# A change to a kernel

A Trainium2 kernel in Tile for eight cores. Each change is traced through the code before it is run; then its result is given, and at the end why.

## The inputs

From the reference program:

~~~python
D_MODEL = 1024
BATCH = 1
SEQ = 256
DEPTH = 2
HEAD_DIM = D_MODEL // 8
DILATED_CONFIGS = ((128, 1), (512, 4), (2048, 16))
N_GROUPS = len(DILATED_CONFIGS)
N_SLOT_HEADS = 4
N_ATTN_HEADS = N_GROUPS * N_SLOT_HEADS
QKV_WIDTH = 3 * N_ATTN_HEADS * HEAD_DIM
ATTN_WIDTH = N_SLOT_HEADS * HEAD_DIM
N_MEM = 256
N_MEM_HEADS = 4
MEM_WIDTH = N_MEM_HEADS * HEAD_DIM
N_FOURIER_GROUPS = 4
FOURIER_GROUP_DIM = HEAD_DIM
FOURIER_WIDTH = N_FOURIER_GROUPS * FOURIER_GROUP_DIM
MIX_WIDTH = ATTN_WIDTH + MEM_WIDTH
D_FF = ((8 * D_MODEL // 3 + 255) // 256) * 256
N_EXPERTS = 8
TOP_K = 2
D_FF_EXPERT = 7 * D_MODEL // 2
ALPHA = (2.0 * DEPTH) ** 0.25
BETA = (8.0 * DEPTH) ** -0.25
LN_EPS = 1e-5
NEG_INF = -1e30
N_EVEN = (DEPTH + 1) // 2
N_ODD = DEPTH // 2
kernel_name = "hybrid_dilated_fourier_memory_moe_encoder"
~~~

The reference program's inputs, by name, type and shape, before any split over the cores:

~~~text
x: bfloat16 [1, 256, 1024]
mem: bfloat16 [1, 256, 1024]
a_w_in: bfloat16 [1, 1024, 5120]
a_w_mem_kv: bfloat16 [1, 1024, 1024]
a_w_out: bfloat16 [1, 1024, 1024]
a_ln1_g: bfloat16 [1, 1024]
a_ln1_b: bfloat16 [1, 1024]
a_ffn_gate: bfloat16 [1, 1024, 2816]
a_ffn_up: bfloat16 [1, 1024, 2816]
a_ffn_down: bfloat16 [1, 2816, 1024]
a_ln2_g: bfloat16 [1, 1024]
a_ln2_b: bfloat16 [1, 1024]
b_w_in: bfloat16 [1, 1024, 1024]
b_fourier_g: bfloat16 [1, 4, 128]
b_w_mem_kv: bfloat16 [1, 1024, 1024]
b_w_out: bfloat16 [1, 1024, 1024]
b_ln1_g: bfloat16 [1, 1024]
b_ln1_b: bfloat16 [1, 1024]
b_router_w: bfloat16 [1, 1024, 8]
b_router_b: bfloat16 [1, 8]
b_moe_gate: bfloat16 [1, 8, 1024, 3584]
b_moe_up: bfloat16 [1, 8, 1024, 3584]
b_moe_down: bfloat16 [1, 8, 3584, 1024]
b_ln2_g: bfloat16 [1, 1024]
b_ln2_b: bfloat16 [1, 1024]
~~~

## The kernel

This version passes the check below. Parts that the changes do not touch are left out, as marked.

~~~python
import numpy as np
import concourse.bass as bass
from concourse import mybir
F32 = mybir.dt.float32
BF = mybir.dt.bfloat16
I32 = mybir.dt.int32
ALU = mybir.AluOpType
AF = mybir.ActivationFunctionType
AX = mybir.AxisListType
GROUPS = [list(range(8))]
ALL = ("core_a", "core_b", "hbm")
ALPHA = float(4.0 ** 0.25)
EPS = 1e-5
BIG = 1e34
def input_shard_spec():
    return {
        "a_ffn_gate": (None, None, ALL),
        "a_ffn_up": (None, None, ALL),
        "a_ffn_down": (None, ALL, None),
        "b_w_in": (None, None, ALL),
        "b_w_mem_kv": (None, None, ALL),
        "b_w_out": (None, ALL, None),
        "b_moe_gate": (None, ("core_a", "core_b"), None, "hbm"),
        "b_moe_up": (None, ("core_a", "core_b"), None, "hbm"),
        "b_moe_down": (None, ("core_a", "core_b"), "hbm", None),
    }
def _bf16(a):
    import ml_dtypes
    return np.ascontiguousarray(a).astype(ml_dtypes.bfloat16)
def _constants():
    p = np.arange(128)
    ident = np.eye(128, dtype=np.float32)
    ang = 2 * np.pi * np.outer(p, p) / 128
    cd = np.cos(ang) / np.sqrt(128.0)
    sd = np.sin(ang) / np.sqrt(128.0)
    common = np.concatenate([ident, cd, sd], axis=1)
    dil = ((64, 1), (64, 4), (64, 16))
    q = np.arange(256)
    core_b = np.zeros((8, 128, 512), np.float32)
    core_f = np.zeros((8, 128, 26), np.float32)
    slopes = np.exp2(-(np.arange(1, 13, dtype=np.float32) * np.float32(8.0 / 12)))
    for c in range(8):
        if c < 6:
            g, a = c // 2, c % 2
            side, d = dil[g]
            diff = q[None, :] - q[:, None]
            ok = (diff % d == 0) & (np.abs(diff) <= side * d)
            dm = np.where(ok, np.abs(diff), BIG)
            for h in range(2):
                sl = -slopes[g * 4 + 2 * a + h]
                hi = np.float32(_bf16(np.array([sl]))[0])
                core_f[c, :, h] = hi
                core_f[c, :, 20 + h] = sl - hi
            rel = [a, 2 + a, 4 + a]
        else:
            dm = np.zeros((256, 256))
            rel = [c]
        core_b[c, :, 0:512] = dm.reshape(2, 128, 256).transpose(1, 0, 2).reshape(128, 512)
        core_f[c, :, 2:10] = -1e30
        for r in rel:
            core_f[c, :, 2 + r] = 0.0
        core_f[c, 0:8, 10:18] = np.eye(8)
        core_f[c, c // 2 * 2, 18] = 1.0
        core_f[c, c // 2 * 2 + 1, 19] = 1.0
        core_f[c, :, 22] = p
        core_f[c, :, 23] = p + 128
        core_f[c, :, 24 + c // 4] = 1.0 if c >= 4 else np.sqrt(128.0) / 16.0
    odd = 2 * np.pi * np.outer(p, 2 * p + 1) / 256
    dft = np.concatenate([np.cos(odd), np.sin(odd)], axis=1) / np.sqrt(128.0)
    dist = np.concatenate([_bf16(core_b), core_f.view(_bf16(ident).dtype)], axis=2)
    return _bf16(common), np.ascontiguousarray(dist), _bf16(dft)
def kernel(tc, ins, outs):
    nc = tc.nc
    common_np, dist_np, dft_np = _constants()
    cst_common = nc.inline_tensor(common_np, name="cst_common")
    cst_dist = nc.inline_tensor(dist_np, name="cst_dist")
    cst_dft = nc.inline_tensor(dft_np, name="cst_dft")
    V, A, P, S, G = nc.vector, nc.scalar, nc.tensor, nc.sync, nc.gpsimd
    from contextlib import ExitStack
    with ExitStack() as es:
        ET = mybir.EngineType
        es.enter_context(tc.manual_schedule(engines={ET.SP, ET.Activation, ET.PE, ET.DVE}))
        keep = es.enter_context(tc.sbuf_pool(name="keep", bufs=1))
        psp = es.enter_context(tc.psum_pool(name="psp", bufs=4))
        def pbig(dt=F32):
            return psp.tile([128, 512 if dt == F32 else 1024], dt, tag="big", name="pbig")
        def ph(dt=F32):
            return psp.tile([128, 512 if dt == F32 else 1024], dt, tag="h", name="ph", bufs=3)
        warm_bank = [psp.tile([128, 512], F32, tag="w", name="warm", bufs=1)]
        zb = keep.tile([128, 512], BF, name="zb")
        V.memset(zb[:], 0.0)
        def warm(n):
            for _ in range(n):
                P.matmul(warm_bank[0][:], lhsT=zb[:, 0:128], rhs=zb[:], start=True, stop=True)
        cmn = keep.tile([128, 384], BF, name="cmn")
        cb = keep.tile([128, 564], BF, name="cb")
        cft = keep.tile([128, 256], BF, name="cft")
        cf = cb[:, 512:564].bitcast(F32)
        ident = cmn[:, 0:128]
        cd = cmn[:, 128:256]
        sd = cmn[:, 256:384]
        tri = keep.tile([128, 128], BF, name="tri")[:]
        iota_f = keep.tile([128, 256], BF, name="iota_f")[:]
        alphaI = keep.tile([128, 128], F32, name="alphaI")[:]
        BLK, XO = 24576, 6 * 24576 + 16384
        arena = es.enter_context(tc.sbuf_pool(name="arena", bufs=1))
        cur = {}
        def at(region, shape, dt, name):
            n = int(np.prod(shape[1:])) * (2 if dt == BF else 4)
            o = cur.get(region, region)
            cur[region] = o + (n + 31) // 32 * 32
            return arena.tile(shape, dt, name=name, offset=o)
        wg = [arena.tile([128, 8, 512], BF, name=f"wg{j}", offset=j * BLK) for j in range(4)]
        wu = [arena.tile([128, 8, 512], BF, name=f"wu{j}", offset=j * BLK + 8192) for j in range(4)]
        wd = [arena.tile([128, 4, 1024], BF, name=f"wd{j}", offset=j * BLK + 16384) for j in range(4)]
        R4, R5, R6, RX = 4 * BLK, 5 * BLK, 6 * BLK, XO + 8192
        xr = at(R4, [128, 2, 1024], BF, "xr")
        mr = at(R4, [128, 2, 1024], BF, "mr")
        wq = at(R4, [128, 8, 256], BF, "wq")
        wk = at(R4, [128, 8, 256], BF, "wk")
        wv = at(R4, [128, 8, 256], BF, "wv")
        wo = at(R5, [128, 2, 1024], BF, "wo")
        w2kv = at(R5, [128, 8, 128], BF, "w2kv")
        gr = at(R6, [18, 512], BF, "gr")
        fg = at(R6, [128, 8, 352], BF, "fg")
        fu = at(R6, [128, 8, 352], BF, "fu")
        fd = at(RX, [128, 3, 1024], BF, "fd")
        xin = ins["x"][0].rearrange("(t p) d -> p t d", p=128)
        S.dma_start(out=xr[:, 0, :], in_=xin[:, 0, :])
        S.dma_start(out=cmn[:, 0:128], in_=cst_common[:, 0:128])
        S.dma_start(out=xr[:, 1, :], in_=xin[:, 1, :])
        S.dma_start(out=mr[:], in_=ins["mem"][0].rearrange("(t p) d -> p t d", p=128))
        V.memset(gr[:], 0.0)
        G.iota(iota_f, pattern=[[1, 256]], base=0, channel_multiplier=0, allow_small_or_imprecise_dtypes=True)
        pid = nc.partition_id()
        ismem = nc.snap((pid + 2) // 8, min_val=0, max_val=1)
        par = nc.snap(pid % 2, min_val=0, max_val=1)
        grp = nc.snap(pid % 4, min_val=0, max_val=3)
        gb = keep.tile([128, 72], F32, name="gb")
        mean = keep.tile([128, 128], BF, name="mean")[:]
        xres = keep.tile([128, 8, 32], F32, name="xres")
        kvs = keep.tile([128, 256], BF, name="kvs")
        gsc = keep.tile([128, 2], F32, name="gsc")
        v2 = keep.tile([128, 2, 128], BF, name="v2")
        w2in = at(XO, [128, 8, 128], BF, "w2in")
        w2out = at(XO, [128, 1024], BF, "w2out")
        kvx = at(XO, [128, 8, 256], BF, "kvx")
        rw = keep.tile([128, 2, 32], BF, name="rw")
        rwf = keep.tile([128, 8, 8], F32, name="rwf")
        src = [keep.tile([128, 8, 4, 32], BF, name=f"src{k}") for k in range(2)]
        recv = [keep.tile([128, 8, 128], BF, name=f"recv{k}") for k in range(2)]
        evs = [keep.tile([128, 4, 256], BF, name=f"every{k}") for k in range(2)]
        every = [evs[b // 4][:, b % 4, :] for b in range(8)]
        lgx = keep.tile([8, 8, 32], F32, name="lgx")
        lgs = keep.tile([8, 32], F32, name="lgs")
        lgc = keep.tile([8, 1], F32, name="lgc")
        pay = [keep.tile([128, 4, 32], BF, name=f"pay{k}") for k in range(2)]
        zt = [keep.tile([128, 4, 32], F32, name=f"zt{k}") for k in range(2)]
        sq = [keep.tile([128, 4, 32], F32, name=f"sq{k}") for k in range(2)]
        zq = [[keep.tile([128, 4, 32], BF, name=f"zq{k}{q}") for q in range(2)] for k in range(2)]
        ms = keep.tile([128, 64], F32, name="ms")
        dgl = keep.tile([128, 8, 128], BF, name="dgl")
        tm = keep.tile([128, 64], F32, name="tm")
        onesb = keep.tile([128, 128], BF, name="onesb")
        epsc = keep.tile([128, 1], F32, name="epsc")
        SYNC = mybir.DependencyInfo(mybir.DependencyClass.Sync, mybir.DependencyReason.DATA)
        queue = []
        def pump(us, after):
            while queue and us > 0.3:
                if us < 0.6 and len(queue[0]) == 3:
                    queue[0:1] = queue[0][2]
                us -= queue[0][0]
                for d in queue.pop(0)[1]():
                    if after is not None:
                        tc.add_manual_dep(d.ins, after.ins.name, SYNC, reason="pace")
        def rsqrt(o, i):
            A.activation(out=o, in_=i, func=AF.Ln, bias=epsc[:, 0:1], scale=1.0)
            return A.activation(out=o, in_=o, func=AF.Exp, scale=-0.5)
        def table(silu):
            A.preload_act_table_set("silu_and_others" if silu else "natural_log_exp_and_others")
        table(False)
        def copy(eng, o, i):
            return A.activation(out=o, in_=i, func=AF.Copy) if eng is A else V.tensor_copy(o, i)
        def a2a():
            with tc.collective(replica_groups=GROUPS, shared_outs=[t[:] for t in recv], sems=2) as cc:
                incs = [cc.remote_dma_broadcast_einops(
                    recv[k][:], src[k][:].rearrange("p s b t -> p s (b t)"), remote_sem=cc.sems[k],
                    rearrange="R p S f -> S p R f") for k in range(2)]
                for k in range(2):
                    cc.wait_inc(cc.sems[k], incs[k], acquire=[recv[k][:]])
        def ag(dst, s, pat="R p f -> S p R f"):
            with tc.collective(replica_groups=GROUPS, shared_outs=[dst], sems=1) as cc:
                (sem,) = cc.sems
                inc = cc.remote_dma_broadcast_einops(dst, s, remote_sem=sem, repeat=pat)
                cc.wait_inc(sem, inc, acquire=[dst])
        def agx(*ahead):
            pairs = [(d[:], s_[:], "R p f -> S p R f") for d, s_ in ahead]
            pairs += [(evs[k][:].rearrange("p b (r t) -> p b r t", r=8), pay[k][:], "R p b t -> S p b R t")
                      for k in range(2)]
            outs_ = [d[:] for d, s_ in ahead] + [t[:] for t in evs]
            with tc.collective(replica_groups=GROUPS, shared_outs=outs_, sems=len(pairs)) as cc:
                incs = [cc.remote_dma_broadcast_einops(d, s_, remote_sem=cc.sems[i], repeat=pat)
                        for i, (d, s_, pat) in enumerate(pairs)]
                for i, inc in enumerate(incs):
                    cc.wait_inc(cc.sems[i], inc, acquire=[outs_[i]])
        rows = lambda w: w.rearrange("(h p c) f -> p h c f", p=128, c=4)
        cols = lambda ap, b: ap.rearrange("p (h f c) -> p h c f", f=128, c=4)[:, b // 4, b % 4, :]
        xflat = xres[:].rearrange("p b t -> p (b t)")
        def residual():
            ps = [pbig(), pbig()]
            for k in range(2):
                P.matmul(ps[k][:, 0:128], lhsT=alphaI, rhs=xflat[:, k * 128:(k + 1) * 128], start=True, stop=False,
                         skip_group_check=True)
            return ps
        def layernorm(ps, gi, bi, n=(0, 0, 0), router=False, last=False):
            z = [p[:, 0:128].rearrange("p (b t) -> p b t", b=4) for p in ps]
            pm = ph()
            flat = lambda ap: ap.rearrange("p b t -> p (b t)")
            for k in range(2):
                for r in range(8):
                    P.matmul(ps[k][:, 0:128], lhsT=ident, rhs=recv[k][:, r, :], start=False, stop=r == 7,
                             skip_group_check=True)
                A.activation(out=flat(zq[k][1][:]), in_=ps[k][:, 0:128], func=AF.Square)
                i = A.activation(out=flat(zq[k][0][:]), in_=ps[k][:, 0:128], func=AF.Copy)
            pump(n[0], i)
            for k in range(2):
                for q in (1, 0):
                    for b in range(4):
                        P.matmul(pm[:, q * 32:(q + 1) * 32], lhsT=mean, rhs=zq[k][q][:, b, :],
                                 start=k == 0 and q == 1 and b == 0, stop=k == 1 and b == 3, skip_group_check=True)
            i = V.tensor_copy(ms[:, 0:32], pm[:, 0:32])
            pump(n[1], i)
            bc = lambda ap: ap.unsqueeze(1).to_broadcast([128, 4, 32])
            bg = lambda k, i: gb[:, i * 8 + 4 * k:i * 8 + 4 * k + 4].unsqueeze(2).to_broadcast([128, 4, 32])
            V.tensor_tensor(out=tm[:, 0:32], in0=ms[:, 0:32], in1=ms[:, 0:32], op=ALU.mult)
            V.tensor_tensor(out=zt[0][:], in0=z[0], in1=bc(ms[:, 0:32]), op=ALU.subtract)
            i = V.tensor_tensor(out=tm[:, 32:64], in0=pm[:, 32:64], in1=tm[:, 0:32], op=ALU.subtract)
            pump(n[2], i)
            warm(4 if router else 7 if last else 0)
            rsqrt(tm[:, 0:32], tm[:, 32:64])
            V.tensor_tensor(out=zt[1][:], in0=z[1], in1=bc(ms[:, 0:32]), op=ALU.subtract)
            for k in range(2):
                V.tensor_tensor(out=sq[k][:], in0=zt[k][:], in1=bg(k, gi), op=ALU.mult)
            if router:
                psm = ph()
                for b in range(8):
                    P.matmul(psm[0:8, 32:64], lhsT=rwf[:, b, :], rhs=sq[b // 4][:, b % 4, :], start=b == 0, stop=b == 7)
            for k in range(2):
                V.tensor_tensor(out=zt[k][:], in0=sq[k][:], in1=bc(tm[:, 0:32]), op=ALU.mult)
            if router:
                V.tensor_tensor(out=lgs[:], in0=psm[0:8, 32:64], in1=tm[0:8, 0:32], op=ALU.mult)
            for k in range(2):
                i = V.tensor_tensor(out=pay[k][:], in0=zt[k][:], in1=bg(k, bi), op=ALU.add)
                if router and k == 0:
                    V.tensor_scalar(out=lgs[:], in0=lgs[:], scalar1=lgc[:, 0:1], scalar2=None, op0=ALU.add)
            if not last:
                for k in range(2):
                    V.tensor_tensor(out=xres[:, 4 * k:4 * k + 4, :], in0=zt[k][:], in1=bg(k, bi), op=ALU.add)
            return i
        def evac_y(j, ps):
            return copy(V if j % 2 == 0 else A,
                        src[j // 2][:, :, 2 * j % 4:2 * j % 4 + 2, :].rearrange("p s b t -> p b s t"),
                        ps[:].rearrange("p (b s t) -> p b s t", b=2, s=8))
        win = rows(ins["a_w_in"][0])
        wmk = ins["a_w_mem_kv"][0].rearrange("(p c) f -> p c f", p=128)
        own = lambda t, lo, hi: t[bass.ds(pid, 1), :, lo:hi].rearrange("o p f -> (o p) f")
        def either(t, a, b, between):
            i1 = [S.dma_start(out=t[:, 4 * h:4 * h + 4, :], in_=a[:, h], cond=pid < 6, bounds_check="skip_entire_dma")
                  for h in range(2)]
            between()
            i2 = S.dma_start(out=t, in_=b, cond=pid >= 6, bounds_check="skip_entire_dma")
            for i in i1:
                tc.declare_no_dep(i2.ins, i.ins, reason="only one of the two runs")
            return i1
        def reads(mm, load):
            for i in load:
                tc.add_manual_dep(mm.ins, i.ins.name, SYNC, reason="either load")
        for h in range(2):
            S.dma_start(out=wq[:, 4 * h:4 * h + 4, :], in_=win[:, h, :, bass.ds(pid * 256 + ismem * 3072, 256)])
        wk_a = either(wk[:], win[:, :, :, bass.ds(pid * 256 + 1536, 256)], wmk[:, :, bass.ds(par * 256, 256)],
                      lambda: S.dma_start(out=cb[:], in_=own(cst_dist, 0, 564)))
        wv_a = either(wv[:], win[:, :, :, bass.ds(pid * 256 + 3072, 256)], wmk[:, :, bass.ds(par * 256 + 512, 256)],
                      lambda: S.dma_start(out=wo[:], in_=ins["a_w_out"][
                          0, bass.ds(par * 256 + ismem * 512, 256), :].rearrange("(c p) d -> p c d", p=128)))
        V.memset(mean, 1.0 / 1024.0)
        V.memset(onesb[:], 1.0)
        V.memset(epsc[:], EPS)
        mg, mu = [[rows(ins[k][0, x]) for x in range(2)]
                  for k in ("b_moe_gate", "b_moe_up")]
        md = [ins["b_moe_down"][0, x].rearrange("(c p) d -> p c d", p=128) for x in range(2)]
        wkv = ins["b_w_mem_kv"][0].rearrange("(p c) f -> p c f", p=128)
        w2i = rows(ins["b_w_in"][0])
        def dma(out, in_, us):
            return us, lambda: [S.dma_start(out=out, in_=in_)]
        def halves(t, w):
            return [dma(t[:, 4 * h:4 * h + 4], w[:, h], 1.1) for h in range(2)]
        for i, k in enumerate(("a_ln1_g", "a_ln1_b", "a_ln2_g", "a_ln2_b", "b_ln1_g", "b_ln1_b", "b_ln2_g",
                               "b_ln2_b")):
            G.dma_start(out=gr[i * 2:(i + 1) * 2, :], in_=ins[k][0].rearrange("(c f) -> c f", f=512))
        G.dma_start(out=gr[16:17, 0:8], in_=ins["b_router_b"][:, :])
        G.dma_start(out=gr[17:18, 0:128], in_=ins["b_fourier_g"][0, bass.ds(grp, 1), :])
        queue += halves(fg, rows(ins["a_ffn_gate"][0]))
        queue += halves(fu, rows(ins["a_ffn_up"][0]))
        queue += [dma(w2kv[:, c:c + 4, :], wkv[:, c:c + 4, :], 0.4) for c in (0, 4)]
        queue += [dma(fd[:, i, :], ins["a_ffn_down"][0, i * 128:i * 128 + 128, :], 0.8) for i in range(2)]
        queue += [dma(fd[0:96, 2, :], ins["a_ffn_down"][0, 256:352, :], 0.6)]
        queue += [dma(cmn[:, 128:384], cst_common[:, 128:384], 0.2), dma(cft[:], cst_dft[:, :], 0.2)]
        queue += [dma(w2in[:, 4 * h:4 * h + 4], w2i[:, h], 0.4) for h in range(2)]
        queue += [dma(w2out[:], ins["b_w_out"][0], 0.75)]
        queue.append(dma(rw[:], ins["b_router_w"][0].rearrange("(h p c) e -> p h (c e)", h=2, c=4), 0.1))
        def block(j):
            q = []
            def whole(parts):
                q.append((0.8, lambda: [S.dma_start(out=o, in_=i) for o, i in parts(2)],
                          [(0.4, lambda k=k: [S.dma_start(out=o, in_=i) for o, i in parts(1)[k:k + 1]])
                           for k in range(2)]))
            for h in (2 * j, 2 * j + 1):
                o, i = h % 7 * 256, h % 2 * 256
                for t, w in ((wg, mg), (wu, mu)):
                    for k in range(2):
                        whole(lambda n, t=t, w=w, k=k, h=h, o=o, i=i: [
                            (t[j][:, 4 * k + c:4 * k + c + 2 * n, i:i + 256], w[h // 7][:, k, c:c + 2 * n, o:o + 256])
                            for c in range(0, 4, 2 * n)])
                if j < 6:
                    for f in (2 * h, 2 * h + 1):
                        whole(lambda n, f=f: [
                            (wd[j][:, f % 4, k:k + n * 512], md[f // 14][:, f % 14, k:k + n * 512])
                            for k in range(0, 1024, n * 512)])
            return q
        for j in range(4):
            queue += block(j)
        pump(5.2, None)
        warm(8)
        xmT = at(R5, [128, 2, 8, 256], BF, "xmT")
        def transposed(i, r):
            for t in range(2):
                for k in range(2):
                    pt = pbig(BF)
                    for c in range(4):
                        P.transpose(pt[:, c * 128:(c + 1) * 128], r[4 * k + c][:, t, :], ident)
                    copy(A if k else V, xmT[:, i, 4 * k:4 * k + 4, t * 128:(t + 1) * 128],
                         pt[:, 0:512].rearrange("p (c f) -> p c f", c=4))
        transposed(0, [xr[:].rearrange("p t (h f c) -> p t h c f", h=2, c=4)[:, :, b // 4, b % 4] for b in range(8)])
        warm(2)
        transposed(1, [mr[:].rearrange("p t (f c) -> p c t f", c=8)[:, c] for c in range(8)])
        V.tensor_scalar(out=alphaI, in0=ident, scalar1=ALPHA, scalar2=None, op0=ALU.mult)
        qT = at(R5, [128, 2, 256], BF, "qT")
        kT = at(R5, [128, 2, 256], BF, "kT")
# ... lines 349 to 356 left out
        for h in range(2):
            for i, c in ((0, h), (1, 20 + h)):
                V.tensor_scalar(out=dg[:, h, i, :], in0=ident, scalar1=cf[:, c:c + 1], scalar2=None, op0=ALU.mult)
        xkv = lambda c, lo, n: xmT[:, bass.ds(ismem, 1), c, lo:lo + n].rearrange("p o f -> p (o f)")
        for h in range(2):
            pk = ph()
            for c in range(8):
                reads(P.matmul(pk[:, 0:256], lhsT=wk[:, c, h * 128:(h + 1) * 128], rhs=xkv(c, 0, 256),
                               start=c == 0, stop=c == 7), wk_a)
            copy(V, kT[:, h, :], pk[:, 0:256])
        sc = [pbig() for _ in range(2)]
        for t in range(2):
            for h in range(2):
                for i in range(2):
                    P.matmul(sc[t][:, h * 256:(h + 1) * 256], lhsT=dg[:, h, i, :], rhs=cb[:, t * 256:(t + 1) * 256],
                             start=h == 0 and i == 0, stop=False, skip_group_check=True)
        pr = at(R5, [128, 2, 2, 256], BF, "pr")
        ml = at(R6, [128, 8], F32, "ml")
        nm = at(R6, [128, 4], F32, "nm")
        last = None
        for t in range(2):
            for h in range(2):
                P.matmul(sc[t][:, h * 256:(h + 1) * 256], lhsT=qT[:, h, t * 128:(t + 1) * 128], rhs=kT[:, h, :],
                         start=False, stop=True, skip_group_check=True)
            V.tensor_reduce(out=ml[:, t * 2:t * 2 + 2], in_=sc[t][:].rearrange("p (h k) -> p h k", h=2), axis=AX.X,
                            op=ALU.max)
            V.tensor_scalar(out=nm[:, t * 2:t * 2 + 2], in0=ml[:, t * 2:t * 2 + 2], scalar1=-1.0, scalar2=None,
                            op0=ALU.mult)
            for h in range(2):
                k = t * 2 + h
                last, prev = A.activation(out=pr[:, t, h, :], in_=sc[t][:, h * 256:(h + 1) * 256], func=AF.Exp,
                                    bias=nm[:, k:k + 1], scale=1.0, accum_out=ml[:, 4 + k:5 + k]), last
        V.tensor_copy(xres[:], xmT[:, 0, :, bass.ds(pid * 32, 32)])
        pv = ph()
        for t in range(2):
            for c in range(8):
                reads(P.matmul(pv[:, t * 256:(t + 1) * 256], lhsT=xkv(c, t * 128, 128), rhs=wv[:, c, :],
                               start=c == 0, stop=c == 7), wv_a)
        copy(A, vv[:].rearrange("p t f -> p (t f)"), pv[:])
        mlx = at(R6, [128, 8, 8], F32, "mlx")
# ... lines 397 to 399 left out
        for t in range(2):
            pt = ph(BF)
            for h in range(2):
                for kc in range(2):
                    o = (h * 2 + kc) * 128
                    P.transpose(pt[:, o:o + 128], pr[:, t, h, kc * 128:(kc + 1) * 128], ident)
            copy(V, prT[:, t].rearrange("p h k q -> p (h k q)"), pt[:, 0:512])
        po = pbig()
# ... lines 408 to 414 left out
        for c in range(4):
            P.transpose(pt[:, c * 18:c * 18 + 18], gr[:].rearrange("v (f c) -> v c f", c=4)[:, c, :], ident[0:18, 0:18])
        P.transpose(pt[:, 72:90], gr[:, 0:128], ident[0:18, 0:18])
        copy(A, gb[:, 0:64].rearrange("p (v c) -> p c v", c=4),
             pt[:, 0:72].rearrange("p (c v) -> p c v", c=4)[:, :, 0:16])
        copy(A, gb[:, 64:66], pt[:, 88:90])
        warm(6)
        mm = at(R6, [128, 8, 4], F32, "mm")
        V.tensor_tensor(out=mm[:], in0=mlx[:, :, 0:4], in1=cf[:, 2:10].unsqueeze(2).to_broadcast([128, 8, 4]),
                        op=ALU.add)
        mx = at(R6, [128, 4], F32, "mx")
        V.tensor_reduce(out=mx[:], in_=mm[:].rearrange("p r k -> p k r"), axis=AX.X, op=ALU.max)
        ee = at(R6, [128, 9, 4], F32, "ee")
        V.tensor_tensor(out=ee[:, 0:8, :], in0=mm[:], in1=mx[:].unsqueeze(1).to_broadcast([128, 8, 4]),
                        op=ALU.subtract)
        V.tensor_tensor(out=ee[:, 8, :], in0=ml[:, 0:4], in1=mx[:], op=ALU.subtract)
        A.activation(out=ee[:].rearrange("p r k -> p (r k)"), in_=ee[:].rearrange("p r k -> p (r k)"), func=AF.Exp)
        V.tensor_tensor(out=mm[:], in0=ee[:, 0:8, :], in1=mlx[:, :, 4:8], op=ALU.mult)
        V.tensor_reduce(out=mx[:], in_=mm[:].rearrange("p r k -> p k r"), axis=AX.X, op=ALU.add)
        V.reciprocal(mx[:], mx[:])
        hw = at(R6, [128, 4], F32, "hw")
        last = V.tensor_tensor(out=hw[:], in0=ee[:, 8, :], in1=mx[:], op=ALU.mult)
        pump(2.9, last)
        ob = at(R5, [128, 4, 128], BF, "ob")
        pt = ph(BF)
        for t in range(2):
            V.tensor_tensor(out=ob[:, 2 * t:2 * t + 2, :], in0=po[:, t * 256:(t + 1) * 256].rearrange("p (h d) -> p h d", h=2),
                            in1=hw[:, 2 * t:2 * t + 2].unsqueeze(2).to_broadcast([128, 2, 128]), op=ALU.mult)
            for h in range(2):
                o = h * 256 + t * 128
                P.transpose(pt[:, o:o + 128], ob[:, t * 2 + h, :], ident)
        oT = at(R6, [128, 2, 256], BF, "oT")
        copy(V, oT[:].rearrange("p h q -> p (h q)"), pt[:, 0:512])
        warm(1)
        for j in range(4):
            py = pbig()
            for i in range(2):
                for h in range(2):
                    b = 2 * j + i
                    P.matmul(py[:, i * 256:(i + 1) * 256], lhsT=cols(wo[:, h, :], b), rhs=oT[:, h, :],
                             start=h == 0, stop=h == 1)
            last = evac_y(j, py)
# ... lines 457 to 471 left out
        for f in range(3):
# ... lines 473 to 480 left out
            pump((3.2, 1.6, 1.6)[f], last)
            V.tensor_tensor(out=ha[0:m, f, :], in0=hs[0:m, f, :], in1=pg[0:m, 256:512], op=ALU.mult)
        pys = [pbig() for _ in range(4)]
        for part in ((0, 1), (2,)):
# ... lines 485 to 497 left out
        for t in range(2):
            P.transpose(pt[:, t * 128:(t + 1) * 128],
                        kvx[:, bass.ds(grp + 4, 1), t * 128:(t + 1) * 128].rearrange("p o m -> p (o m)"), ident)
        A.activation(out=v2[:].rearrange("p t f -> p (t f)"), in_=pt[:, 0:256], func=AF.Copy, scale=cf[:, 25:26])
        V.tensor_tensor(out=gsc[:, 0:1], in0=gb[:, 65:66], in1=cf[:, 24:25], op=ALU.mult)
        V.tensor_scalar(out=gsc[:, 1:2], in0=gsc[:, 0:1], scalar1=-1.0, scalar2=None, op0=ALU.mult)
        V.tensor_scalar(out=tri, in0=iota_f[:, 0:128], scalar1=cf[:, 22:23], scalar2=None, op0=ALU.is_gt)
        V.tensor_copy(rwf[:].rearrange("p b e -> p (b e)"), rw[:].rearrange("p h f -> p (h f)"))
        ps = residual()
        pc = ph()
        for b in range(8):
            P.matmul(pc[0:8, 0:1], lhsT=rwf[:, b, :], rhs=gb[:, 40 + b:41 + b], start=b == 0, stop=b == 7)
        V.tensor_tensor(out=lgc[:], in0=pc[0:8, 0:1], in1=gb[0:8, 64:65], op=ALU.add)
        last = layernorm(ps, 2, 3, n=(0.8, 0, 0.4))
        pump(4.8, last)
# ... lines 513 to 516 left out
        for j in (4, 5, 6):
            wg.append(arena.tile([128, 8, 512], BF, name=f"wg{j}", offset=j * BLK))
            wu.append(arena.tile([128, 8, 512], BF, name=f"wu{j}", offset=j * BLK + 8192))
            if j < 6:
                wd.append(arena.tile([128, 4, 1024], BF, name=f"wd{j}", offset=j * BLK + 16384))
# ... lines 522 to 535 left out
        for t in range(2):
            P.matmul(ps2[:, t * 256:(t + 1) * 256], lhsT=q2T[:, t * 128:(t + 1) * 128],
                     rhs=kvx[:, bass.ds(grp, 1), :].rearrange("p o m -> p (o m)"), start=True, stop=True)
        bs = at(RX, [128, 2, 6], F32, "bs")
        mv = at(RX, [128, 2, 2], F32, "mv")
# ... lines 541 to 550 left out
        rsqrt(rs[:], mv[:, :, 1])
        V.tensor_reduce(out=m2[:], in_=ps2[:].rearrange("p (t m) -> p t m", t=2), axis=AX.X, op=ALU.max)
        last = V.tensor_scalar(out=m2[:], in0=m2[:], scalar1=-1.0, scalar2=None, op0=ALU.mult)
        pump(1.6, last)
        for t in range(2):
            A.activation(out=p2e[:, t, :], in_=ps2[:, t * 256:(t + 1) * 256], func=AF.Exp, bias=m2[:, t:t + 1],
                         scale=1.0, accum_out=l2[:, t:t + 1])
            V.tensor_scalar(out=un[:, t, :], in0=pu[t][:, 0:128], scalar1=mv[:, t, 0:1], scalar2=rs[:, t:t + 1],
                            op0=ALU.subtract, op1=ALU.mult)
        V.tensor_tensor(out=us[:, 0, :], in0=un[:, 0, :], in1=un[:, 1, :], op=ALU.add)
        V.tensor_tensor(out=us[:, 1, :], in0=un[:, 0, :], in1=un[:, 1, :], op=ALU.subtract)
        p1 = ph()
        for t in range(2):
# ... lines 564 to 566 left out
        for t in range(2):
            last = V.tensor_scalar(out=p2n[:, t, :], in0=p2e[:, t, :], scalar1=l2[:, t:t + 1], scalar2=None,
                                   op0=ALU.mult)
        pump(0.8, last)
        tt = at(RX, [128, 2, 128, 2], BF, "tt")
# ... lines 572 to 577 left out
        for t in range(2):
            for kc in range(2):
                o = kc * 256 + t * 128
                P.transpose(pt[:, o:o + 128], p2n[:, t, kc * 128:(kc + 1) * 128], ident)
        p2T = at(RX, [128, 2, 256], BF, "p2T")
        copy(V, p2T[:].rearrange("p k q -> p (k q)"), pt[:, 0:512])
# ... lines 584 to 609 left out
        psn = psp.tile([128, 512], F32, tag="w", name="psn", bufs=1)
# ... lines 611 to 613 left out
        for t in range(2):
            P.matmul(psm[:, t * 10:(t + 1) * 10], lhsT=lgx[:, t * 4:(t + 1) * 4, :].rearrange("p r t -> p (r t)"),
                     rhs=cf[0:8, 10:20], start=True, stop=True)
        lg = psm[:, 0:20].rearrange("p (t e) -> p t e", t=2)
        mx8 = at(RX, [128, 2, 8], F32, "mx8")
        for t in range(2):
            V.max(out=mx8[:, t, :], in_=psm[:, t * 10:t * 10 + 8])
        mk = at(RX, [128, 2, 2], F32, "mk")
        mkb = at(RX, [128, 2, 2], BF, "mkb")
# ... lines 623 to 626 left out
        def tokens_first(k, t):
            pt = pbig(BF)
            for b in range(4):
                P.transpose(pt[:, b * 128:(b + 1) * 128], every[4 * k + b][:, t * 128:(t + 1) * 128], ident)
            pts.append(pt)
        for t in range(2):
# ... lines 633 to 644 left out
        ni = at(RX, [128, 2], I32, "ni")
        V.tensor_scalar(out=ni[:], in0=psn[:, 4:6], scalar1=1.0, scalar2=None, op0=ALU.max)
        copy(A, x3[0][:, 512:1024], pts[2][:, 0:512])
        sel = [at(RX, [128, 2, 256], BF, f"sel{x}") for x in range(2)]
        def select(x):
            for t in range(2):
                V.tensor_scalar(out=sel[x][:, t, :], in0=iota_f, scalar1=pos[:, 2 * t + x:2 * t + x + 1],
                                scalar2=mk[:, t, x:x + 1], op0=ALU.is_equal, op1=ALU.mult)
        SHP, REG = {}, {}
        ONE = {eng: eng.to_reg(1) for eng in (P, A, V)}
        PAIR = {eng: (eng.to_reg(256), eng.to_reg(2)) for eng in (A, V)}
        KINDS = {P: (0, 1, 2), A: (0, 2, 4), V: (0, 2, 4)}
        def size(x, i):
            for eng in (P, A, V):
                if i == 0:
                    REG[eng, x] = eng.value_load(ni[0:1, x:x + 1])
                k = KINDS[eng][i]
                n = REG[eng, x] if i == 0 else (REG[eng, x] - 1) // 128 * ((0, 128, 256, 512, 1024)[k] - 1) + 1
                SHP[eng, x, k] = eng.shape_register(3 * x + i)
                u = ONE[eng]
                pair = PAIR[eng] if i == 0 and eng is not P else (u, u)
                eng.move_shape([SHP[eng, x, k]], [[(u, n), pair, (u, u), (u, u)]])
        on = lambda eng, x, ap, k=0: ap.shape_from_register(SHP[eng, x, k])
        select(0)
        copy(A, x3[1][:, 512:1024], pts[3][:, 0:512])
# ... lines 670 to 672 left out
        xes = [[p[:, i, :] for p in ps_ for i in range(2)] for ps_ in xep]
        two = lambda ap: ap.rearrange("p (i f) -> p i f", i=2)
        def gather(x):
            pxs = [pbig() for _ in range(4)]
            for half, t in ((0, 0), (0, 1), (1, 0), (1, 1)):
                for b in range(4 * half, 4 * half + 4):
                    P.matmul(on(P, x, pxs[b // 2][:, b % 2 * 256:b % 2 * 256 + 256]),
                             lhsT=x3[t][:, b * 128:(b + 1) * 128], rhs=on(P, x, sel[x][:, t, :]),
                             start=t == 0 and b % 2 == 0, stop=t == 1, skip_group_check=True)
            for j in range(4):
                eng = A if j % 2 else V
                copy(eng, on(eng, x, xep[x][j]), on(eng, x, two(pxs[j][:])))
        gather(0)
        dd = at(RX, [128, 2, 3], F32, "dd")
        V.tensor_tensor(out=dd[:, :, 0:1], in0=mx8[:, :, 1:2], in1=mx8[:, :, 0:1], op=ALU.subtract)
        V.tensor_tensor(out=dd[:, :, 1:3], in0=lg[:, :, 8:10], in1=mx8[:, :, 0:1].to_broadcast([128, 2, 2]),
                        op=ALU.subtract)
        A.activation(out=dd[:].rearrange("p t e -> p (t e)"), in_=dd[:].rearrange("p t e -> p (t e)"), func=AF.Exp)
        table(True)
        select(1)
        gp = [psp.tile([128, 512], F32, tag="w", name="gp0", bufs=1), ph()]
# ... lines 694 to 702 left out
        def gates():
            V.tensor_scalar(out=rc[:], in0=dd[:, :, 0], scalar1=1.0, scalar2=None, op0=ALU.add)
            V.reciprocal(rc[:], rc[:])
            V.tensor_tensor(out=dd[:, :, 1:3], in0=dd[:, :, 1:3], in1=mk[:], op=ALU.mult)
            for i in range(2):
                G.tensor_copy(rb[:, i], mk[:, :, i:i + 1].to_broadcast([128, 2, 128]))
            V.tensor_tensor(out=we[:], in0=dd[:, :, 1:3], in1=rc[:].unsqueeze(2).to_broadcast([128, 2, 2]), op=ALU.mult)
            for i in range(2):
                G.tensor_copy(rb[:, 2 + i], we[:, :, i:i + 1].to_broadcast([128, 2, 128]))
        def scatter_weights(x, bank):
# ... lines 713 to 716 left out
            for t in range(2):
                P.matmul(bank[:, 256 + t * 128:384 + t * 128], lhsT=g[:, t, :], rhs=ident, start=False, stop=True,
                         skip_group_check=True)
            copy(A, ppw[:], bank[:])
            for s in range(2):
                G.tensor_scalar(out=swT[x][:, s, :], in0=ppw[:, 0:256], scalar1=cf[:, 22 + s:23 + s], scalar2=None,
                                op0=ALU.is_equal)
                G.tensor_tensor(out=swT[x][:, s, :], in0=swT[x][:, s, :], in1=ppw[:, 256:512], op=ALU.mult)
        yp = []
        def down(fs, j):
            for f in fs:
                w, x = wd[f // 4][:, f % 4, :], f // 14
                for b in (2 * j, 2 * j + 1):
                    P.matmul(on(P, x, yp[j][:, (b % 2) * 256:(b % 2) * 256 + 256]),
                             lhsT=w[:, b * 128:(b + 1) * 128], rhs=on(P, x, act[(f // 2) % 3][:, f % 2, :]),
                             start=f % 14 == 0 and b % 2 == 0, stop=f % 14 == 13, skip_group_check=True)
        yT = every
        def evac_yT(x, j):
            eng = A if j % 2 else V
            copy(eng, on(eng, x, evs[j // 2][:, j % 2 * 2:j % 2 * 2 + 2, :]), on(eng, x, two(yp[j][:])))
        def transpose_y(b, s, o):
            if s == 0:
                P.transpose(o, yT[b][:, 0:128], ident)
            else:
                P.matmul(on(P, 0, o, 1), lhsT=yT[b][:, 128:256], rhs=on(P, 0, ident, 1), start=True, stop=True,
                         is_transpose=True)
        yt = []
        def transposes_B():
            yt.extend([pbig() for _ in range(4)])
            for b in range(8):
                for s in range(2):
                    o, r = yt[b // 2][:, s * 256 + b % 2 * 128:s * 256 + b % 2 * 128 + 128], ident
                    if s == 1:
                        o, r = on(P, 1, o, 1), on(P, 1, r, 1)
                    P.matmul(o, lhsT=yT[b][:, s * 128:s * 128 + 128], rhs=r, start=b % 2 == 0 and s == 0, stop=False,
                             skip_group_check=True)
        def down_slots(f, js):
            for j in js:
                for s in range(2):
                    o, r = yt[j][:, s * 256:s * 256 + 256], wd[f // 4][:, f % 4, j * 256:(j + 1) * 256]
                    if s == 1:
                        o, r = on(P, 1, o, 2), on(P, 1, r, 2)
                    P.matmul(o, lhsT=act[(f // 2) % 3][:, f % 2, s * 128:s * 128 + 128], rhs=r, start=False,
                             stop=f == 27, skip_group_check=True)
        def evac_slots(js):
            for j in js:
                eng = A if j % 2 else V
                copy(eng, yy[1][:, 0, j * 256:(j + 1) * 256], yt[j][:, 0:256])
                copy(eng, on(eng, 1, yy[1][:, 1, j * 256:(j + 1) * 256], 2), on(eng, 1, yt[j][:, 256:512], 2))
        yy = [xe[:].rearrange("p b f -> p (b f)").rearrange("p (t f) -> p t f", t=2)]
        def scatter(x, j, py):
            for i in range(2):
                b = 2 * j + i
                for s in range(2):
                    o, r = py[:, i * 256:(i + 1) * 256], swT[x][:, s, :]
                    if s == 1:
                        o, r = on(P, x, o, 2), on(P, x, r, 2)
                    P.matmul(o, lhsT=cols(yy[x][:, s, :], b), rhs=r, start=x == 0 and i == 0 and s == 0,
                             stop=x == 1 and s == 1, skip_group_check=True)
        def transposes_A():
            for s, bank in ((0, gp[1]), (1, up[1])):
                pt = bank[:].bitcast(BF)
                for b in range(8):
                    transpose_y(b, s, pt[:, b * 128:(b + 1) * 128])
                if s == 0:
                    copy(V, yy[0][:, 0, 0:512], pt[:, 0:512])
                    copy(A, yy[0][:, 0, 512:1024], pt[:, 512:1024])
                else:
                    copy(A, on(A, 0, yy[0][:, 1, :], 4), on(A, 0, pt, 4))
        IDLE = P.shape_register(8)
        for it in range(14):
# ... lines 788 to 828 left out
            if it == 2:
                wd.append(arena.tile([128, 4, 1024], BF, name="wd6", offset=0))
# ... lines 831 to 835 left out
            if it == 6:
                yyB = arena.tile([128, 2, 1024], BF, name="yyB", offset=BLK)
# ... lines 838 to 855 left out
        for j, py in enumerate((gp[0], up[0], gp[1], up[1])):
# ... lines 857 to 861 left out
        warm_bank[0] = psp.tile([128, 512], F32, tag="w", name="warm2", bufs=1)
        g7b = arena.tile([128, 8, 32], BF, name="g7b", offset=2 * BLK + 4096)
        brow = [arena.tile([32, 512], BF, name=f"brow{k}", offset=2 * BLK + 4608 + k * 1024) for k in range(2)]
# ... lines 865 to 891 left out
        def centre(k):
            V.tensor_tensor(out=pay[k][:], in0=ps[k][:, 0:128].rearrange("p (b t) -> p b t", b=4),
                            in1=ms[:, 0:32].unsqueeze(1).to_broadcast([128, 4, 32]), op=ALU.subtract)
        V.tensor_copy(tm[0:32, 1:3], st[0:32, 0:2])
        centre(0)
        V.scalar_tensor_tensor(out=rs, in0=tm[0:32, 1:2], scalar=tm[0:32, 1:2], in1=tm[0:32, 2:3],
                               op0=ALU.mult, op1=ALU.subtract)
# ... lines 899 to 901 left out
        fin = [arena.tile([32, 512], BF, name=f"fin{k}", offset=2 * BLK + k * 1024) for k in range(2)]
        allf = [arena.tile([32, 8, 512], BF, name=f"allf{k}", offset=BLK + k * 8192) for k in range(2)]
# ... lines 904 to 921 left out
~~~

## The check

Each version is built for the chip and then run in the instruction-level simulator with its race detector on. The run must end, and the outputs must be finite and agree with the reference within bounds. A version can fail by a data race, a semaphore race, a deadlock, NaN or inf, wrong values, a read of memory that it has not written, or a refusal by the build. The simulator fills memory that was never written with NaN and refuses most reads of bytes that still belong to an earlier tile. Tile gives a tile its slot at its first write; tiles of one tag take their slots in the order in which the code first writes them, while other ready work may be reordered; a deadlock over slots is found when the kernel is built.

## Change 1, to the kernel above

~~~diff
--- before.py
+++ after.py
@@ -34,18 +34,12 @@
     cd = np.cos(ang) / np.sqrt(128.0)
     sd = np.sin(ang) / np.sqrt(128.0)
     common = np.concatenate([ident, cd, sd], axis=1)
-    dil = ((64, 1), (64, 4), (64, 16))
-    q = np.arange(256)
-    core_b = np.zeros((8, 128, 512), np.float32)
-    core_f = np.zeros((8, 128, 26), np.float32)
+    core_f = np.zeros((8, 128, 27), np.float32)
     slopes = np.exp2(-(np.arange(1, 13, dtype=np.float32) * np.float32(8.0 / 12)))
     for c in range(8):
         if c < 6:
             g, a = c // 2, c % 2
-            side, d = dil[g]
-            diff = q[None, :] - q[:, None]
-            ok = (diff % d == 0) & (np.abs(diff) <= side * d)
-            dm = np.where(ok, np.abs(diff), BIG)
+            core_f[c, :, 26] = 4 ** g
             for h in range(2):
                 sl = -slopes[g * 4 + 2 * a + h]
                 hi = np.float32(_bf16(np.array([sl]))[0])
@@ -53,9 +47,8 @@
                 core_f[c, :, 20 + h] = sl - hi
             rel = [a, 2 + a, 4 + a]
         else:
-            dm = np.zeros((256, 256))
+            core_f[c, :, 26] = 1.0
             rel = [c]
-        core_b[c, :, 0:512] = dm.reshape(2, 128, 256).transpose(1, 0, 2).reshape(128, 512)
         core_f[c, :, 2:10] = -1e30
         for r in rel:
             core_f[c, :, 2 + r] = 0.0
@@ -67,13 +60,12 @@
         core_f[c, :, 24 + c // 4] = 1.0 if c >= 4 else np.sqrt(128.0) / 16.0
     odd = 2 * np.pi * np.outer(p, 2 * p + 1) / 256
     dft = np.concatenate([np.cos(odd), np.sin(odd)], axis=1) / np.sqrt(128.0)
-    dist = np.concatenate([_bf16(core_b), core_f.view(_bf16(ident).dtype)], axis=2)
-    return _bf16(common), np.ascontiguousarray(dist), _bf16(dft)
+    return _bf16(common), core_f, _bf16(dft)
 def kernel(tc, ins, outs):
     nc = tc.nc
-    common_np, dist_np, dft_np = _constants()
+    common_np, core_np, dft_np = _constants()
     cst_common = nc.inline_tensor(common_np, name="cst_common")
-    cst_dist = nc.inline_tensor(dist_np, name="cst_dist")
+    cst_core = nc.inline_tensor(core_np, name="cst_core")
     cst_dft = nc.inline_tensor(dft_np, name="cst_dft")
     V, A, P, S, G = nc.vector, nc.scalar, nc.tensor, nc.sync, nc.gpsimd
     from contextlib import ExitStack
@@ -93,9 +85,9 @@
             for _ in range(n):
                 P.matmul(warm_bank[0][:], lhsT=zb[:, 0:128], rhs=zb[:], start=True, stop=True)
         cmn = keep.tile([128, 384], BF, name="cmn")
-        cb = keep.tile([128, 564], BF, name="cb")
+        cb = keep.tile([128, 512], BF, name="cb")
+        cf = keep.tile([128, 27], F32, name="cf")[:]
         cft = keep.tile([128, 256], BF, name="cft")
-        cf = cb[:, 512:564].bitcast(F32)
         ident = cmn[:, 0:128]
         cd = cmn[:, 128:256]
         sd = cmn[:, 256:384]
@@ -129,10 +121,20 @@
         S.dma_start(out=xr[:, 0, :], in_=xin[:, 0, :])
         S.dma_start(out=cmn[:, 0:128], in_=cst_common[:, 0:128])
         S.dma_start(out=xr[:, 1, :], in_=xin[:, 1, :])
-        S.dma_start(out=mr[:], in_=ins["mem"][0].rearrange("(t p) d -> p t d", p=128))
         V.memset(gr[:], 0.0)
         G.iota(iota_f, pattern=[[1, 256]], base=0, channel_multiplier=0, allow_small_or_imprecise_dtypes=True)
         pid = nc.partition_id()
+        S.dma_start(out=cf, in_=cst_core[bass.ds(pid, 1), :, :].rearrange("o p f -> (o p) f"))
+        S.dma_start(out=mr[:], in_=ins["mem"][0].rearrange("(t p) d -> p t d", p=128))
+        dist = arena.tile([128, 512], F32, name="dist", offset=6 * BLK)
+        far = [arena.tile([128, 512], F32, name=f"far{i}", offset=6 * BLK + 2048 + i * 2048) for i in range(2)]
+        G.iota(dist[:].rearrange("p (t k) -> p t k", t=2), pattern=[[-128, 2], [1, 256]], base=0, channel_multiplier=-1,
+               allow_small_or_imprecise_dtypes=True)
+        V.tensor_scalar(out=dist[:], in0=dist[:], scalar1=0.0, scalar2=None, op0=ALU.abs_max)
+        V.tensor_scalar(out=far[0][:], in0=dist[:], scalar1=cf[:, 26:27], scalar2=0.0, op0=ALU.mod, op1=ALU.is_gt)
+        V.tensor_scalar(out=far[1][:], in0=dist[:], scalar1=1.0 / 64, scalar2=cf[:, 26:27], op0=ALU.mult, op1=ALU.is_gt)
+        V.tensor_tensor(out=far[0][:], in0=far[0][:], in1=far[1][:], op=ALU.max)
+        V.scalar_tensor_tensor(out=cb[:], in0=far[0][:], scalar=BIG, in1=dist[:], op0=ALU.mult, op1=ALU.max)
         ismem = nc.snap((pid + 2) // 8, min_val=0, max_val=1)
         par = nc.snap(pid % 2, min_val=0, max_val=1)
         grp = nc.snap(pid % 4, min_val=0, max_val=3)
@@ -263,25 +265,24 @@
                         ps[:].rearrange("p (b s t) -> p b s t", b=2, s=8))
         win = rows(ins["a_w_in"][0])
         wmk = ins["a_w_mem_kv"][0].rearrange("(p c) f -> p c f", p=128)
-        own = lambda t, lo, hi: t[bass.ds(pid, 1), :, lo:hi].rearrange("o p f -> (o p) f")
-        def either(t, a, b, between):
-            i1 = [S.dma_start(out=t[:, 4 * h:4 * h + 4, :], in_=a[:, h], cond=pid < 6, bounds_check="skip_entire_dma")
-                  for h in range(2)]
-            between()
-            i2 = S.dma_start(out=t, in_=b, cond=pid >= 6, bounds_check="skip_entire_dma")
-            for i in i1:
-                tc.declare_no_dep(i2.ins, i.ins, reason="only one of the two runs")
-            return i1
+        def either(*loads):
+            firsts = [[S.dma_start(out=t[:, 4 * h:4 * h + 4, :], in_=a[:, h], cond=pid < 6, bounds_check="skip_entire_dma")
+                       for h in range(2)] for t, a, b in loads]
+            for (t, a, b), first in zip(loads, firsts):
+                i2 = S.dma_start(out=t, in_=b, cond=pid >= 6, bounds_check="skip_entire_dma")
+                for i in first:
+                    tc.declare_no_dep(i2.ins, i.ins, reason="only one of the two runs")
+            return firsts
         def reads(mm, load):
             for i in load:
                 tc.add_manual_dep(mm.ins, i.ins.name, SYNC, reason="either load")
         for h in range(2):
             S.dma_start(out=wq[:, 4 * h:4 * h + 4, :], in_=win[:, h, :, bass.ds(pid * 256 + ismem * 3072, 256)])
-        wk_a = either(wk[:], win[:, :, :, bass.ds(pid * 256 + 1536, 256)], wmk[:, :, bass.ds(par * 256, 256)],
-                      lambda: S.dma_start(out=cb[:], in_=own(cst_dist, 0, 564)))
-        wv_a = either(wv[:], win[:, :, :, bass.ds(pid * 256 + 3072, 256)], wmk[:, :, bass.ds(par * 256 + 512, 256)],
-                      lambda: S.dma_start(out=wo[:], in_=ins["a_w_out"][
-                          0, bass.ds(par * 256 + ismem * 512, 256), :].rearrange("(c p) d -> p c d", p=128)))
+        wk_a, wv_a = either((wk[:], win[:, :, :, bass.ds(pid * 256 + 1536, 256)], wmk[:, :, bass.ds(par * 256, 256)]),
+                            (wv[:], win[:, :, :, bass.ds(pid * 256 + 3072, 256)],
+                             wmk[:, :, bass.ds(par * 256 + 512, 256)]))
+        S.dma_start(out=wo[:], in_=ins["a_w_out"][
+            0, bass.ds(par * 256 + ismem * 512, 256), :].rearrange("(c p) d -> p c d", p=128))
         V.memset(mean, 1.0 / 1024.0)
         V.memset(onesb[:], 1.0)
         V.memset(epsc[:], EPS)
~~~

### Trace

1. The diff, hunk by hunk.
   - `_constants`: drops `dil`, `q`, `core_b` and `dm`. `core_f` grows to `(8, 128, 27)`, with column 26 holding `4 ** g` for c < 6 and `1.0` otherwise.
   - Return value and `cst_core`: float32 `[8,128,27]` replaces the packed bf16 `cst_dist`.
   - `cb` shrinks to `[128, 512]` BF; `cf` becomes its own `[128, 27]` F32 tile in `keep`.
   - Load of `mr` moved after a new load of `cf`. New arena tiles: `dist` at `6 * BLK`, `far0` at `6 * BLK + 2048`, `far1` at `6 * BLK + 4096`, each `[128, 512]` F32. One G iota and five V instructions build `cb`.
   - `either` takes several loads; the `cb` load goes away; the `wo` load comes after all the pairs.

2. Is the generated table the same as the removed one? The removed table put query/key distance at `[p, t*256 + k]`, that is |k - (128t + p)|. The iota has `pattern=[[-128, 2], [1, 256]]` and `channel_multiplier=-1`, so it gives -128t + k - p. For p=0, t=0, k=0 it is 0; for p=5, t=1, k=200 it is 67; for p=127, t=1, k=0 it is -255. `abs_max` with 0.0 makes these magnitudes. The numbers agree.

3. Is the mask the same? The old condition was diff % d == 0 and |diff| <= 64d, with d = 1, 4, 16. The new `far[0]` is (dist mod 4**g) > 0, and `far[1]` is dist/64 > 4**g. Multiplying by 1/64 is exact. At g=0, dist 64 gives 1 > 1, false, and 65 gives true, which matches. At g=2 the limit 1024 is never reached, as before. `far[0]*BIG` max `dist` gives BIG or dist. For c >= 6 entries beyond 64 become BIG where they were 0, but columns 0, 1, 20 and 21 stay zero there, so `dg` is zero and 0 times a finite bf16 1e34 is 0. Values close correctly.

4. Operands of the new V instructions: all SBUF, F32 in, scalars either immediates or `cf[:, 26:27]` F32. The output `cb` is BF in SBUF. The iota is on G into SBUF. Who writes `cf` first? `S.dma_start(out=cf, in_=cst_core[bass.ds(pid, 1), ...])` fills all 27 columns on 128 partitions, ahead of the first read by `far[0]`. `pid` is defined on the line before. No fault shows here.

5. The loads. `either` issues all conditional `a` halves and then the `b` loads. `zip(loads, firsts)` pairs `wk` with its own two halves and `wv` with its own. `wk_a` and `wv_a` unpack in that order, and `reads` still attaches both halves. `wo` keeps its source. The removed `own` had its one printed use in the removed `cb` load; the omitted lines could not be searched for others.

6. Space in `keep`: 1128 bytes become 1024 + 108 before padding, a small growth. In the arena the three new tiles lie within `6 * BLK` to `6 * BLK + 6144`, below `XO`, so the arena's extent does not grow.

7. What else lives at those offsets? `R6 = 6 * BLK`. `gr = at(R6, [18, 512], BF, "gr")` starts the cursor, so `gr` is at 147456 and takes 512*2 = 1024 bytes. `fg` follows at 148480 with 8*352*2 = 5632 bytes, ending at 154112; `fu` starts there. `dist` covers 147456 to 149504, `far0` 149504 to 151552, `far1` 151552 to 153600. The new tiles are made by `arena.tile(..., offset=...)` and not by `at`, so the cursor does not step over them. `dist` therefore covers all of `gr` on its 18 partitions, and the first 1024 bytes of `fg`; the `far` tiles lie inside `fg`.

8. Is the overlap with `fg` harmful? `fg`'s first write is a queued load, issued by `pump(5.2, None)` after the block that builds `cb`. Tile gives `fg` its slot at that write, and the load can wait until `dist` and `far` are released by the last of the five V instructions. That wait taken alone is on earlier work only, so it closes.

9. Is the overlap with `gr` the same case? `gr`'s first write is `V.memset(gr[:], 0.0)`, which the code places before the iota. So `gr` owns 147456 to 148480 when the iota wants `dist`. A tile is released after all its accessors. `gr`'s accessors go on far later: the `G.dma_start(out=gr[i * 2:(i + 1) * 2, :], ...)` loads, the loads of rows 16 and 17, and the PE reads `P.transpose(pt[:, c * 18:c * 18 + 18], gr[:]....)` and `P.transpose(pt[:, 72:90], gr[:, 0:128], ...)`, which stand after `po = pbig()`. The iota's write must wait for the last of them.

10. Can PE reach those transposes? PE is in `manual_schedule(engines={ET.SP, ET.Activation, ET.PE, ET.DVE})`, so its order is the code's. Before them stand the score matmuls `P.matmul(sc[t][...], lhsT=dg[:, h, i, :], rhs=cb[:, t * 256:(t + 1) * 256], ...)`. Those read `cb`, whose only writer now is `V.scalar_tensor_tensor(out=cb[:], in0=far[0][:], ..., in1=dist[:], ...)`. That needs `dist`, which needs the iota. The cycle: iota waits for `gr`'s release; the release waits for the PE transposes of `gr`; these stand behind matmuls on `cb`; `cb` waits for the iota.

11. The cycle has a second arm. DVE is also in code order, so `V.tensor_scalar(out=dist[:], ...abs_max)` blocks every later V instruction, including the even copies into `xmT`, which PE needs even earlier.

12. Could G, which is not in the manual set, run the iota before the memset and so give `dist` the bytes first? Then `V.memset(gr[:], 0.0)` has to wait for `dist`'s release, whose last reader is the `scalar_tensor_tensor` on DVE. DVE's order puts the memset ahead of that instruction, so DVE waits on itself. Both orders are blocked.

13. Could the overlap show up as a race or a wrong value instead? That would need two live tiles to share bytes without a wait. The check's rules describe slots taken at first write and slot deadlocks found at build, so the wait is the expected form.

14. Weighing: the table, the mask, the load pairs and the space hold up. The one fault is `dist` placed at `offset=6 * BLK` on top of the live `gr`, and it is met on every order of the first writes. The forecast is a deadlock over arena bytes, found when the kernel is built.

Verdict before the run: it deadlocks (chance of passing: 4 in 100).

### Result

The version deadlocked.

~~~text
concourse.bass_interp.DeadlockException: Deadlock detected!
Tile dist_152 (needed by I-155, InstIota from kernel.py::131) is waiting for a slot of tag 'offset=147456 bytes=2048 bufs=1 align_bytes=32' of pool 'arena' (bufs=1); live tiles on the bytes of that tag's free slots: gr_134.
Tile pbig_336 (needed by I-337, InstMatmult from kernel.py::341) is waiting for a slot of tag 'big' of pool 'psp' (bufs=4); all of that tag's slots are held by pbig_292, pbig_304, pbig_318, pbig_330.
If the tiles on a line above must be live at the same time, raise bufs= for their tag or give some of them another tag.
If tiles on the same bytes must be live at the same time, give one of them other bytes, for example with offset= or a larger ring window.
Core 0, ins I-156, InstTensorScalarPtr from kernel.py::133 deadlocked waiting for instruction I-155, InstIota from kernel.py::131 to complete in instruction I-156
Core 0, ins I-157, InstTensorScalarPtr from kernel.py::134 deadlocked waiting for instruction I-156, InstTensorScalarPtr from kernel.py::133 to complete in instruction I-157
Core 0, ins I-157, InstTensorScalarPtr from kernel.py::134 deadlocked waiting for instruction I-155, InstIota from kernel.py::131 to complete in instruction I-157
Core 0, ins I-158, InstTensorScalarPtr from kernel.py::135 deadlocked waiting for instruction I-156, InstTensorScalarPtr from kernel.py::133 to complete in instruction I-158
Core 0, ins I-158, InstTensorScalarPtr from kernel.py::135 deadlocked waiting for instruction I-155, InstIota from kernel.py::131 to complete in instruction I-158
Core 0, ins I-158, InstTensorScalarPtr from kernel.py::135 deadlocked waiting for instruction I-157, InstTensorScalarPtr from kernel.py::134 to start in instruction I-158
Core 0, ins I-159, InstTensorTensor from kernel.py::136 deadlocked waiting for instruction I-157, InstTensorScalarPtr from kernel.py::134 to complete in instruction I-159
[cut]
~~~

## Trying a fix

Step 9 found it: I-155, the iota at line 131, needs dist_152 at 147456 while gr_134 is live there; steps 10 and 11 close the cycle. Full pbig slots follow from the stalled DVE. The scratch needs bytes first written later: wg0's, at offset 0.

~~~diff
--- before.py
+++ after.py
@@ -127,6 +127,6 @@
         S.dma_start(out=cf, in_=cst_core[bass.ds(pid, 1), :, :].rearrange("o p f -> (o p) f"))
         S.dma_start(out=mr[:], in_=ins["mem"][0].rearrange("(t p) d -> p t d", p=128))
-        dist = arena.tile([128, 512], F32, name="dist", offset=6 * BLK)
-        far = [arena.tile([128, 512], F32, name=f"far{i}", offset=6 * BLK + 2048 + i * 2048) for i in range(2)]
+        dist = arena.tile([128, 512], F32, name="dist", offset=0)
+        far = [arena.tile([128, 512], F32, name=f"far{i}", offset=2048 + i * 2048) for i in range(2)]
         G.iota(dist[:].rearrange("p (t k) -> p t k", t=2), pattern=[[-128, 2], [1, 256]], base=0, channel_multiplier=-1,
                allow_small_or_imprecise_dtypes=True)
~~~

The three tiles take bytes 0 to 6144, inside wg0's 8192. The first pump spends its 5.2 on fg, fu and w2kv, so wg0's loads come later and, for these bytes, wait only for the iota and five early DVE instructions. No printed tile owns these bytes before the iota. The space total is unchanged. What remains is a hidden second fault in the generated table, whose arithmetic and operand types look sound, or an early user of block 0 in left-out lines. Chance of passing: 90 in 100.

The patched version stopped with an error in the simulator.

~~~text
concourse.bass_interp.WorkerFailure: Worker process crashed during simulation: 3 (exit code 1), 4 (exit code 1), 5 (exit code 1), 6 (exit code 1), 7 (exit code 1), 8 (exit code 1)
Worker 3 raised NotImplementedError: DVE TensorScalarPtr wait:S[Pool_88]>=2 out=[dt.float32@dist_152_set:[[512, 128], [1, 512]]] in=[dt.float32@dist_152_set:[[512, 128], [1, 512]], 0] op0=AluOpType.abs_max reverse0=False op1=AluOpType.bypass reverse1=False apply_transpose=False is_tensor_scalar_addr=False is_scalar_tensor_tensor=False is_tensor_tensor_scan=False negate_second_output=False  update:S[DVE_88]++1 layer=timed_kernel: abs_max has no VectorE implementation on trn2 (neuron-cc rejects it); use GpSimd
(The other workers' errors are in this exception's `raised`, and on stderr.)
~~~

### A second try, on top of the first

The deadlock is gone and the first cause was right; a second fault that it hid now shows. Worker 3 stops at a VectorE TensorScalarPtr on dist_152 with op0 abs_max, which VectorE lacks on trn2. The change's `V.tensor_scalar(out=dist[:], ..., op0=ALU.abs_max)` is that line. The magnitude is also the maximum of dist and -1.0 times dist, with operations VectorE already runs here. No other printed line uses abs_max, but `ALU.mod` in the next instruction is equally unproven, since the run stopped before it. It can go too: with column 26 holding 4.0 ** -g, the ratio is exact, and storing ratio plus 12582912 in fp32 rounds it to a whole number, because the spacing there is 1. Equality marks multiples, and ratio above 64 is the old range limit.

~~~diff
--- before.py
+++ after.py
@@ -40,5 +40,5 @@
         if c < 6:
             g, a = c // 2, c % 2
-            core_f[c, :, 26] = 4 ** g
+            core_f[c, :, 26] = 4.0 ** -g
             for h in range(2):
                 sl = -slopes[g * 4 + 2 * a + h]
@@ -131,8 +131,11 @@
         G.iota(dist[:].rearrange("p (t k) -> p t k", t=2), pattern=[[-128, 2], [1, 256]], base=0, channel_multiplier=-1,
                allow_small_or_imprecise_dtypes=True)
-        V.tensor_scalar(out=dist[:], in0=dist[:], scalar1=0.0, scalar2=None, op0=ALU.abs_max)
-        V.tensor_scalar(out=far[0][:], in0=dist[:], scalar1=cf[:, 26:27], scalar2=0.0, op0=ALU.mod, op1=ALU.is_gt)
-        V.tensor_scalar(out=far[1][:], in0=dist[:], scalar1=1.0 / 64, scalar2=cf[:, 26:27], op0=ALU.mult, op1=ALU.is_gt)
-        V.tensor_tensor(out=far[0][:], in0=far[0][:], in1=far[1][:], op=ALU.max)
+        V.scalar_tensor_tensor(out=dist[:], in0=dist[:], scalar=-1.0, in1=dist[:], op0=ALU.mult, op1=ALU.max)
+        V.tensor_scalar(out=far[1][:], in0=dist[:], scalar1=cf[:, 26:27], scalar2=None, op0=ALU.mult)
+        V.tensor_scalar(out=far[0][:], in0=far[1][:], scalar1=12582912.0, scalar2=None, op0=ALU.add)
+        V.scalar_tensor_tensor(out=far[0][:], in0=far[0][:], scalar=12582912.0, in1=far[1][:], op0=ALU.subtract,
+                               op1=ALU.is_equal)
+        V.tensor_scalar(out=far[1][:], in0=far[1][:], scalar1=64.0, scalar2=None, op0=ALU.is_gt)
+        V.scalar_tensor_tensor(out=far[0][:], in0=far[0][:], scalar=0.0, in1=far[1][:], op0=ALU.is_equal, op1=ALU.max)
         V.scalar_tensor_tensor(out=cb[:], in0=far[0][:], scalar=BIG, in1=dist[:], op0=ALU.mult, op1=ALU.max)
         ismem = nc.snap((pid + 2) // 8, min_val=0, max_val=1)
~~~

Every operation left in the block is multiply, add, subtract, maximum or a comparison whose name the kernel prints. For distance 5 at g=1 the ratio 1.25 rounds to 1, differs, and is masked; distance 8 gives 2 and is kept. At g=0 the limit still cuts at 65. No space is added, and all operands stay fp32 on the same partitions. The remaining risk is a further fault behind this block, which no run has yet passed. Chance of passing: 90 in 100.

The patched version passed the check.

The run confirms that moving the scratch to byte 0 and replacing `abs_max` and `mod` together suffice under the check; no chip run was made. Both faults are cured. wg0's loads must follow the scratch's last use, which their pace dependency in `pump` on a later DVE instruction already makes them do. `ALU.mod` was never run, so that it had to go is not proven. "all operands stay fp32" is false for the last instruction, whose output is `cb = keep.tile([128, 512], BF, name="cb")`.

## Why change 1 failed

Two rules decide it. The first comes from the check's statement on slots: a tile placed over a live one waits for that tile's last use, and here code order puts that use behind the waiting work. Before the change the only printed tile placed over `gr` was `wg6`, which the code makes after the printed reads of `gr`, and a load filled `cb`.

The second comes from the simulator's refusal: an ALU operation with no implementation on the issuing engine cannot be used there. The build stopped over the slots first and hid this fault. Before the change the host computed the distances with `np.abs`, so no printed VectorE instruction used `abs_max`; the maximum of a value and its negative supplies it from operations that VectorE has.

On a chip. The build stops while the instructions are being ordered, so no program exists and nothing reaches a chip.

The trace in hindsight. Steps 7 and 9 to 11 decided it. The deadlock message confirms the tile pair and the DVE chain.

Step 4 checks memory, dtypes and scalars but not whether DVE has the operations; its "No fault shows here" missed `ALU.abs_max`, as the first try's run shows. `ALU.mod` stood behind it and is absent from the patched version, so the runs leave it open. Step 12 is a side case, not run. Step 14's "The one fault" is refuted: there were at least two.

To carry over. When a change adds scratch tiles at a fixed arena offset, list the tiles already written there and follow the earlier one to its last reader; if that reader stands, on an engine that `manual_schedule` keeps in code order, behind work that needs the scratch, the build deadlocks. Then check that the engine implements each ALU operation the new code gives it, because a stop in the build hides such a refusal.
